# A change to a kernel

A Trainium2 kernel in raw Bass. Each change is traced through the code before it is run; then its result is given, and at the end why.

## The inputs

From the reference program:

~~~python
D_MODEL = 1024
BATCH = 1
SEQ = 512
DEPTH = 1
ROPE_THETA = 10000.0
NORM_EPS = 1e-6
GN_EPS = 1e-5
RET_HEADS = 4
RET_DK = 64
RET_DV = 128
RET_CHUNK = 128
NSA_HEADS = 8
NSA_KV_HEADS = 2
NSA_DK = 64
NSA_GROUP = NSA_HEADS // NSA_KV_HEADS
CMP_BLOCK = 32
CMP_STRIDE = 16
CMP_HID = 256
SLC_BLOCK = 64
SLC_TOPK = 16
SLC_LOCAL = 2
WINDOW = 512
NSA_QBLOCK = 128
SEL_BIG = 1e9
NEG = -1e30
D_RET = RET_HEADS * RET_DV
D_NSA = NSA_HEADS * NSA_DK
D_MIX = D_RET + D_NSA
RET_QK = RET_HEADS * RET_DK
NSA_KV = NSA_KV_HEADS * NSA_DK
NSA_GATES = 3 * NSA_HEADS
SPLITS = [RET_QK, RET_QK, D_RET, D_RET, D_NSA] + [NSA_KV] * 6 + [NSA_GATES]
IN_COLS = sum(SPLITS)
D_FF = 2816
CONV_WIDTH = 3
MIX_WIDTH = D_MODEL
HGRN_WIDTH = MIX_WIDTH // 2
CONV_WIDTH_2 = MIX_WIDTH - HGRN_WIDTH
HGRN_HEAD_DIM = 128
HGRN_HEADS = HGRN_WIDTH // HGRN_HEAD_DIM
CONV_GROUPS = 4
CONV_GROUP_DIM = CONV_WIDTH_2 // CONV_GROUPS
CONV_TAPS = 3
CHUNK = 64
IN_COLS_2 = 4 * HGRN_WIDTH + 3 * CONV_WIDTH_2
def setup_inputs(seed=0):
    out = dict(first_inputs(seed))
    for name, value in second_inputs(seed + 1).items():
        if name != "x":
            out[name + "_2"] = value
    return out
def setup_inputs(seed=0):
    import zlib
    import numpy as np
    out = dict(_drawn_inputs(seed))
    spreads = {}
    factors = {'ret_gn_w': 2.928,
     'cmp_k_pos': 44.85,
     'cmp_v_pos': 4.394,
     'norm_ffn_post': 3.514,
     'norm1_w_2': 6.204,
     'hgrn_onorm_w_2': 25.125,
     'conv_onorm_w_2': 64.0,
     'norm2_w_2': 22.139,
     'final_norm_w_2': 7.759}
    for name, (base, spread) in spreads.items():
        noise = np.random.default_rng([zlib.crc32(name.encode()), seed]).standard_normal(out[name].shape)
        drawn = base * np.exp(spread * noise) if base else spread * noise
        out[name] = __import__('jax').numpy.asarray(drawn.astype(out[name].dtype))
    for name, factor in factors.items():
        out[name] = (out[name] * factor).astype(out[name].dtype)
    return out
~~~

## The kernel

This version passes the check below. Parts that the changes do not touch are left out, as marked.

~~~python
from contextlib import ExitStack
import numpy as np
import concourse.bass as bass
from concourse import mybir
F32 = mybir.dt.float32
F32R = mybir.dt.float32r
U32 = mybir.dt.uint32
I32 = mybir.dt.int32
ACT = mybir.ActivationFunctionType
ALU = mybir.AluOpType
AX = mybir.AxisListType.X
P = 128
D = 1024
S = 512
NT = S // P
NK = D // P
# ... lines 17 to 19 left out
RQ, RK, RV, RG, NQ = 0, 256, 512, 1024, 1536
KCM, VCM, KSL, VSL, KWN, VWN, NG = 2048, 2176, 2304, 2432, 2560, 2688, 2816
IN_COLS = 2840
TAIL = IN_COLS - 5 * 512
RH, NH, GR = 4, 8, 2
DK = 64
# ... lines 26 to 41 left out
def constants():
# ... lines 43 to 53 left out
    cols["sin"] = s.reshape(NT, P, DK).transpose(1, 0, 2).reshape(P, -1)
# ... lines 55 to 69 left out
    decay = np.where(x >= 0, np.exp(np.log(gamma)[None, :, None] * np.maximum(x, 0)), 0.0) * DK ** -0.5
# ... lines 71 to 76 left out
CONST_COLS = [("ident", P), ("ones", P), ("cos", NT * DK), ("sin", NT * DK), ("ccos", DK), ("csin", DK),
# ... lines 78 to 86 left out
def build(nc, d):
    const_at, n_const = offsets(CONST_COLS)
    param_at, n_param = offsets(PARAM_COLS)
    with ExitStack() as ctx:
# ... lines 91 to 97 left out
        def sem(name):
            if name not in sems:
                sems[name] = ctx.enter_context(nc.semaphore(name))
            return sems[name]
# ... lines 102 to 105 left out
        HH, HL = HHr.bitcast(F32), HLr.bitcast(F32)
        RAW = sb("RAW", RING * CW)[:, :].rearrange("p (r n) -> p r n", r=RING)
# ... lines 108 to 113 left out
        A = sb("A", 22528)
        PS = ctx.enter_context(nc.psum_tensor("PS", [P, 8, 512], F32))
        def con(name):
            o, w = const_at[name]
            return CON[:, o:o + w]
# ... lines 119 to 121 left out
        used_misc = [0]
        def misc(n):
            used_misc[0] += n
            assert used_misc[0] <= 1024
            return MISC[:, used_misc[0] - n:used_misc[0]]
        ident = con("ident")
        sumsq, rstd = misc(4), misc(4)
# ... lines 129 to 135 stand in the diff
            after(eng, name)
        def after(eng, name):
            eng.wait_ge(sem("phase_ended"), 3 * (PHASE_ENDS.index(name) + 1))
        def link_for(eng, name):
            count = [0]
            def link(ins):
                count[0] += 1
                ins.then_inc(sem(name), 1)
                eng.wait_ge(sem(name), count[0])
# ... lines 145 to 155 left out
        def split_high(act, c, w=CW):
# ... lines 157 to 159 left out
            wait(act, "chunk_used", number(c, 1 - RING))
            nc.scalar.activation(WHr[:, slot(c), 0:w], RAW[:, slot(c), 0:w], ACT.Copy).then_inc(sem("high_done"), 1)
# ... lines 162 to 167 left out
        def mm3(out, L, R, first, last):
            nc.tensor.matmul(out, L[0], R[0], start=first, stop=False)
            nc.tensor.matmul(out, L[0], R[1], start=False, stop=False)
            return nc.tensor.matmul(out, L[1], R[0], start=False, stop=last)
# ... lines 172 to 174 left out
        def mm_t(pe, c, out, tag=None):
            pe.wait_ge(sem("low_done"), number(c, 1))
            wh = WHr[:, slot(c), :].rearrange("p (k n) -> p k n", k=NK)
            wl = WLr[:, slot(c), :].rearrange("p (k n) -> p k n", k=NK)
            for k in range(NK):
                tile_ready(pe, tag, k)
                last = mm3(out, (wh[:, k, :], wl[:, k, :]), (HHr[:, k, :], HLr[:, k, :]), k == 0, k == NK - 1)
            last.then_inc(sem("chunk_used"), 1)
        def mm_n2(pe, c, q, bank, w=512, tag=None):
            pe.wait_ge(sem("low_done"), number(c, 1))
            wh = WHr[:, slot(c), 0:2 * w].rearrange("p (k n) -> p k n", k=2)
            wl = WLr[:, slot(c), 0:2 * w].rearrange("p (k n) -> p k n", k=2)
            for kk in range(2):
                k = 2 * q + kk
                tile_ready(pe, tag, max(k, NT - 1))
                for t in range(NT):
                    ts = slice(t * P, (t + 1) * P)
                    last = mm3(PS[:, bank + t, 0:w], (HHr[:, k, ts], HLr[:, k, ts]), (wh[:, kk, :], wl[:, kk, :]),
                               k == 0, k == NK - 1)
            last.then_inc(sem("chunk_used"), 1)
        def mm_n1(pe, c, L, first, final):
            pe.wait_ge(sem("low_done"), number(c, 1))
            for t in range(NT):
                ts = slice(t * P, (t + 1) * P)
                for h in range(2):
                    hs = slice(h * 512, (h + 1) * 512)
                    last = mm3(PS[:, 2 * t + h, :], (L[0][:, ts], L[1][:, ts]),
# ... lines 202 to 210 left out
        def rms_act(act, link, src, tag, n=NT):
# ... lines 212 to 221 left out
        def rms_dve(dve, link, tag):
            dve.wait_ge(sem("rms_squares"), NORMS.index(tag) + 1)
            nc.vector.tensor_scalar(rstd, sumsq, 1.0 / D, EPS, ALU.mult, ALU.add).then_inc(sem("rms_mean"), 1)
            dve.wait_ge(sem("rms_root"), NORMS.index(tag) + 1)
            link(nc.vector.reciprocal(rstd, rstd))
        def turn_pe(pe, tag, src):
            for k in range(NK):
                for t in range(NT):
                    if k == 0 and src is XN:
                        pe.wait_ge(sem("rows_normed"), NT * ROWED.index(tag) + t + 1)
                    last = nc.tensor.transpose(PS[:, k, t * P:(t + 1) * P], src[:, t, k * P:(k + 1) * P], ident)
                last.then_inc(sem("tile_turned"), 1)
        def turn_dve(dve, link, tag, scale, bias=None, ready=None):
            for k in range(NK):
                n = NK * TURNS.index(tag) + k
                dve.wait_ge(sem("tile_turned"), n + 1)
                wait(dve, "tile_high", n - 1)
                sc = scale(k)
# ... lines 240 to 243 left out
                else:
                    ins = nc.vector.tensor_scalar(TMP[:, k % 2, :], PS[:, k, :], sc, bias(k), ALU.mult, ALU.add)
# ... lines 246 to 249 left out
        def turn_act(act, tag):
            for k in range(NK):
                act.wait_ge(sem("tile_scaled"), NK * TURNS.index(tag) + k + 1)
                nc.scalar.activation(HHr[:, k, :], TMP[:, k % 2, :], ACT.Copy).then_inc(sem("tile_high"), 1)
        def norm_turn(eng, who, tag, link=None, scale=None, bias=None):
# ... lines 255 to 257 left out
            elif who == "dve":
# ... lines 259 to 262 left out
                turn_dve(eng, link, tag, scale, bias)
# ... lines 264 to 267 left out
        def add_rows(eng, weigh):
            first = row_count[0]
            row_count[0] += NT
            for t in range(NT + 1):
                if t < NT:
                    weigh(t, XN[:, t, :].rearrange("p (a b) -> p a b", a=2)).then_inc(sem("rows_weighted"), 1)
                if t >= 1:
                    eng.wait_ge(sem("rows_weighted"), first + t)
                    nc.vector.tensor_tensor(X[:, t - 1, :], X[:, t - 1, :], XN[:, t - 1, :], ALU.add)\
# ... lines 277 to 279 left out
        def add_normed(eng, who, tag, link=None):
# ... lines 281 to 291 left out
        PJ = A[:, 0:NT * IN_COLS].rearrange("p (t n) -> p t n", t=NT)
        o1 = NT * IN_COLS
        Y = A[:, o1:o1 + 4096].rearrange("p (t n) -> p t n", t=NT)
        o2 = o1 + 4096
        R1 = over("HH", "HH_scratch", 0, 4096, F32)
        R2 = over("HL", "HL_scratch", 0, 4096, F32)
        RT = R1.rearrange("p (k t) -> p k t", k=8)
        QT = R2.rearrange("p (k t) -> p k t", k=8)
        KT = A[:, o2:o2 + 2048].rearrange("p (k t) -> p k t", k=4)
# ... lines 301 to 324 stand in the diff
        bn6, mv = misc(16 * 6), misc(32)
        DUP = R1[:, 0:2048].rearrange("p (w t g j x) -> p w t g j x", w=2, t=NT, g=2, j=2)
        BLK = R1[:, 2048:4096].rearrange("p (w k m) -> p w k m", w=2, k=16)
# ... lines 328 to 333 stand in the diff
        POS = W3[:, 4864:4896].rearrange("p (w k) -> p w k", w=2)
        KC = misc(192).rearrange("p (a n) -> p a n", a=3)
        KCT = misc(64)
        VBD = PJ[:, 0, RQ:RQ + 512].rearrange("p (g r n) -> p g r n", g=2, r=4)
        CT = [[PJ[:, 2 * w + g, RQ:RQ + 512] for g in range(2)] for w in range(2)]
        E4 = R1[:, 0:1024].rearrange("p (t h n) -> p t h n", t=NT, h=NH)
        PTC = R1[:, 1024:2048].rearrange("p (u t) -> p u t", u=8)
        mx4, z4 = misc(32), misc(32)
        gates = misc(NT * 24).rearrange("p (t g h) -> p t g h", t=NT, g=3)
        EX = W3[:, 0:1024].rearrange("p (r x) -> p r x", r=2)
        PT = W3[:, 1024:2048].rearrange("p (r x) -> p r x", r=2)
        OT = W3[:, 2048:3072].rearrange("p (r x) -> p r x", r=2)
# ... lines 346 to 357 left out
        MODROW = W3[:, 3072:4096]
# ... lines 359 to 389 left out
        STG = A[:, 0:16384].rearrange("p (r i t) -> p r i t", r=2, i=P)
# ... lines 391 to 398 left out
        X3 = R1.rearrange("p (t n) -> p t n", t=NT)
# ... lines 400 to 414 left out
        def _(sp):
            def load(c, src, w=CW):
                v = number(c, 1 - RING)
                wait(sp, "low_done", v)
                dst = RAW[:, slot(c), 0:w]
                if len(src.shape) == 3:
                    dst = dst.rearrange("p (a b) -> p a b", a=src.shape[1])
                sp.dma_start(dst, src).then_inc(sem(f"raw_landed{slot(c)}"), 16)
# ... lines 423 to 467 left out
        def _(pool):
# ... lines 469 to 480 left out
            for w in range(2):
                o = (KCM, VCM)[w]
                for t in range(NT):
                    src = PJ[:, t, o:o + 128].rearrange("p (g x) -> p g x", g=2).unsqueeze(2).to_broadcast([P, 2, 2, 64])
                    last = nc.gpsimd.tensor_copy(DUP[:, w, t], src)
# ... lines 486 to 489 left out
            for w in range(2):
                pool.wait_ge(sem("cmp_stored"), w + 1)
                for jj in range(2):
                    for g in range(2):
                        ps = slice(64 * jj, 64 * jj + 64)
                        for half in range(2):
                            src = CT[w][g][ps, :].rearrange("p (n k j) -> p k n j", k=8, j=2)[:, :, half:half + 31, jj]
                            last = nc.gpsimd.tensor_tensor(
                                BLK[ps, w, 8 * half:8 * half + 8, 32 * g:32 * g + 31], src,
                                POS[ps, w, 8 * half:8 * half + 8].unsqueeze(2).to_broadcast([64, 8, 31]), ALU.add)
# ... lines 500 to 508 left out
            def places_apart(t, i):
                pool.wait_ge(sem("eq_summed"), i + (4 * t + 1))
                p3 = PAB.rearrange("p s u -> p (s u)")[:, bass.ds(i * 64, 64)].rearrange("p (h k) -> p h k", k=TOPK).unsqueeze(3)
                it = con("iota")[:, 0:TOPK].unsqueeze(1).unsqueeze(1)
                nc.gpsimd.tensor_tensor(EQ, p3.to_broadcast([P, PH // 2, TOPK, TOPK]),
                                        it.to_broadcast([P, PH // 2, TOPK, TOPK]), ALU.subtract).then_inc(sem("eq_ready"), 1)
            def rows_apart(t, i, rs):
                for r in rs:
                    pool.wait_ge(sem("gm_ready"), i * 8 + (32 * t + 2 * r + 2))
                    rows = OHA[:, 8 * (r % 2):8 * (r % 2) + 8, :]
                    nums = LST[:, t % 2, 0, bass.ds(i * 32 + 8 * r, 8)].unsqueeze(2).to_broadcast([P, 8, P])
                    nc.gpsimd.tensor_tensor(rows, con("iota").unsqueeze(1).to_broadcast([P, 8, P]), nums,
# ... lines 521 to 543 left out
        def _(act):
# ... lines 545 to 551 left out
            for b in range(6):
                w = 512 if b < 5 else TAIL
                for q in range(4):
                    n = 4 * b + q + LEAD
                    split_high(act, (n, 0, 0), CW if n < 20 or n >= 24 else 2 * TAIL)
                act.wait_ge(sem("chunk_used"), 4 * b + 4)
# ... lines 558 to 572 stand in the diff
                    last = nc.scalar.activation(CT[w][g], PS[:, 2 * w + g, :], ACT.Copy)
                last.then_inc(sem("cmp_stored"), 1)
# ... lines 575 to 580 stand in the diff
            for w in range(2):
# ... lines 582 to 596 stand in the diff
                .then_inc(sem("ca_high"), 1)
            nc.scalar.activation(MASKr[:, 0, :], ident, ACT.Copy)
            nc.scalar.activation(MASKr[:, 1, :], con("causal"), ACT.Copy)
            act.wait_ge(sem("cmp_shifted"), 1)
            nc.scalar.activation(E4, E4, ACT.Exp).then_inc(sem("cmp_exp"), 1)
            act.wait_ge(sem("cmp_pt"), 1)
            for n in range(2):
                last = nc.scalar.activation(PTC[:, 4 * n:4 * n + 4, :], PS[:, 4 + n, :].rearrange("p (a b) -> p a b", a=4), ACT.Copy)
            last.then_inc(sem("cmp_pt_stored"), 1)
            barrier(act, "compressed attention")
            for s in range(len(units) + 1):
                if s < len(units):
# ... lines 609 to 611 left out
                    wait(act, "at_turned", s - 1)
# ... lines 613 to 615 left out
                if u >= 0 and u % 2 == 0:
                    w = (units[u][1] + 1) * P
                    act.wait_ge(sem("at_turned"), u + 1)
                    wait(act, "at_pv", u - 1)
                    nc.scalar.activation(PT[:, u % 2, 0:w], PS[:, 2 + u % 2, 0:w], ACT.Copy).then_inc(sem("at_stored0"), 1)
# ... lines 621 to 623 left out
                elif v in (0, 1, 3, 4) and k == NK:
                    act.wait_ge(sem("chunk_used"), FIRST["ada"] + NK * (v + 1))
                    wait(act, "mod_taken", v)
                    nc.scalar.activation(MODROW.rearrange("p (a b) -> p a b", a=2), PS[:, 6:8, :], ACT.Copy)\
                        .then_inc(sem("mod_row"), 1)
            barrier(act, "attention")
            turn_act(act, "mix")
            barrier(act, "turn")
# ... lines 632 to 635 left out
            nc.scalar.preload_act_table(ACT.Gelu_apprx_tanh)
            cu = FIRST["up"]
            with act.Fori(0, NF // 2) as i:
                for j in range(4):
# ... lines 640 to 642 left out
                    nc.scalar.activation(CV[:, j, :], PS[:, j, :], ACT.Copy,
                                         scale=ffc[:, i * 4 + j, 2:3]).then_inc(sem("up_tap"), 1)
                    if j % 2 == 1:
                        act.wait_ge(sem("up_conv"), i * 4 + j)
                        nc.scalar.activation(CV[:, j - 1, :], CV[:, j - 1, :], ACT.Gelu_apprx_tanh)\
                            .then_inc(sem("up_gelu"), 1)
            barrier(act, "up")
            for k in range(NF):
                if k == 0:
                    for m in range(3):
                        nc.scalar.activation(GSHr[:, m, :], GT[:, m, :], ACT.Copy).then_inc(sem("gt_high"), 1)
                c = FIRST["down"] + k
                split_high(act, (c + LEAD, 0, 0))
                if k + 3 < NF:
                    act.wait_ge(sem("chunk_used"), c)
                    nc.scalar.activation(GSHr[:, (k + 3) % 4, :], GT[:, k + 3, :], ACT.Copy)\
# ... lines 659 to 664 left out
            for m in range(24):
# ... lines 666 to 668 left out
                src = PS[:, m % 4, :]
                if kind == 0:
                    ins = nc.scalar.activation(HQ[:, n, :], src, ACT.Copy)
# ... lines 672 to 712 left out
            nc.scalar.activation(HHr[:, 4:8, :], CB, ACT.Copy).then_inc(sem("y2_high"), 1)
# ... lines 714 to 718 left out
            for m in range(17):
                if m < 16:
                    split_high(act, (c0 + m + LEAD, 0, 0))
                    act.wait_ge(sem("chunk_used"), c0 + m + 1)
                    wait(act, "keys_scored", m - 1)
                    nc.scalar.activation(QE[:, m % 2, :], PS[:, m % 4, :], ACT.Copy).then_inc(sem("query_stored"), 1)
                if m >= 1:
                    n = m - 1
                    act.wait_ge(sem("keys_scored"), n + 1)
                    nc.scalar.activation(SS[:, :, n, :], PS[:, 4 + n % 4, :].rearrange("p (t n) -> p t n", t=NT),
                                         ACT.Copy).then_inc(sem("scores_stored"), 1)
# ... lines 730 to 732 left out
            for s_ in range(NT + 2):
                for u in (2 * s_ - 4, 2 * s_ - 3):
                    if u < 0:
                        continue
                    def onehot(i, r):
# ... lines 738 to 741 left out
                        nc.scalar.activation(rows, rows, ACT.Relu, bias=1.0, scale=-1.0).then_inc(sem("rows_ready"), 1)
                    def store(i, qs):
                        for q in qs:
                            act.wait_ge(sem("gm_ready"), i * 4 + (16 * u + q + 5))
                            dst = STG[:, u % 2].rearrange("p i t -> p t i")[:, bass.ds(i * 16 + 4 * q, 4), :]
                            nc.scalar.activation(dst, PS[:, q, :].rearrange("p (t n) -> p t n", t=4), ACT.Copy)\
# ... lines 748 to 750 left out
                    wait(act, f"gates_written{u % 2}", 16 * (u // 2))
# ... lines 752 to 760 left out
                if 1 <= s_ <= NT:
                    act.wait_ge(sem("list_turned"), s_)
                    nc.scalar.activation(LST[:, (s_ - 1) % 2], PS[:, 4, 0:3 * P].rearrange("p (l t) -> p l t", l=3), ACT.Copy)\
# ... lines 764 to 774 left out
            def high(e, m, b):
                act.wait_ge(sem("w_done"), e + 3)
                nc.scalar.activation(WGTr[:, b, 0, m, :], WF[:, m % 2, :], ACT.Copy).then_inc(sem("w_high"), 1)
# ... lines 778 to 803 left out
        def _(dve):
            link = link_for(dve, "dve_step")
            for n in range(LEAD):
                split_low(dve, (n, 0, 0))
            dve.wait_ge(sem("param_landed"), 16)
            dve.wait_ge(sem("x_landed"), 16)
            norm_turn(dve, "dve", "pre1", link, lambda k: par("nmp", k, k + 1))
            for b in range(6):
# ... lines 812 to 820 stand in the diff
                w = S - j * P
                dve.wait_ge(sem("rt_scores"), u + 1)
                if j == 0:
                    wait(dve, "rt_out", h - 1)
                nc.vector.tensor_tensor(SR[:, h % 2, sr_at[j]:sr_at[j] + w], PS[:, u % 4, 0:w], DEC[:, h, 0:w],
                                        ALU.mult).then_inc(sem("rt_decayed"), 1)
            dve.wait_ge(sem("rt_out"), RH)
# ... lines 828 to 836 left out
            nc.vector.tensor_scalar(var, var, GN_EPS, None, ALU.add).then_inc(sem("gn_var"), 1)
            dve.wait_ge(sem("gn_root"), 1)
            link(nc.vector.reciprocal(var, var))
            for t in range(NT):
                for h in range(RH):
                    u = t * 4 + h
                    link(nc.vector.tensor_scalar(Y[:, t, h * P:(h + 1) * P], PS[:, 4 + t, h * P:(h + 1) * P],
                                                 mv[:, 2 * u:2 * u + 1], mv[:, 2 * u + 1:2 * u + 2],
                                                 ALU.subtract, ALU.mult))
                link(nc.vector.tensor_tensor(Y[:, t, 0:512], Y[:, t, 0:512], PJ[:, t, RG:RG + 512], ALU.mult))
            for w in range(2):
                dve.wait_ge(sem("blk_high"), w + 1)
                nc.vector.tensor_tensor(BLLr[:, w], BLK[:, w], BLH[:, w], ALU.subtract).then_inc(sem("blk_low"), 1)
# ... lines 850 to 855 stand in the diff
                    link(nc.vector.tensor_copy(KC[0:64, 0, :], src))
                    nc.vector.tensor_tensor(KC[0:64, 1, :], KC[0:64, 0, :], con("ccos")[0:64, :], ALU.mult)
                    nc.vector.tensor_tensor(KC[0:64, 2, 0:32], KC[0:64, 0, 32:64], con("csin")[0:64, 0:32], ALU.mult)
                    link(nc.vector.tensor_tensor(KC[0:64, 2, 32:64], KC[0:64, 0, 0:32], con("csin")[0:64, 32:64], ALU.mult))
                    nc.vector.tensor_tensor(KC[0:64, 0, :], KC[0:64, 1, :], KC[0:64, 2, :], ALU.add)\
                        .then_inc(sem("kc_roped"), 1)
                    dve.wait_ge(sem("kct_ready"), 1)
                    nc.vector.tensor_copy(KCT[0:64, :], PS[0:64, 5, 0:64]).then_inc(sem("kct_stored"), 1)
                else:
                    dve.wait_ge(sem("vc_ready"), 1)
                    for g in range(2):
                        last = nc.vector.tensor_tensor(
                            VBD[:, g], PS[:, 6 + g, 0:64].unsqueeze(1).to_broadcast([P, 4, 64]),
                            con("four").unsqueeze(2).to_broadcast([P, 4, 64]), ALU.mult)
                    link(last)
            barrier(dve, "compression")
            dve.wait_ge(sem("ca_high"), 1)
            nc.vector.tensor_tensor(CABr[:, 1], CA.unsqueeze(2).to_broadcast([P, NK, P]), CAB[:, 0], ALU.subtract)\
# ... lines 874 to 876 left out
            ok = con("cmp_ok").rearrange("p (t n) -> p t n", t=NT)
            no = con("cmp_no").rearrange("p (t n) -> p t n", t=NT)
            for t in range(NT):
                last = nc.vector.tensor_tensor(E4[:, t], sc[:, t], ok[:, t].unsqueeze(1).to_broadcast([P, NH, 32]), ALU.mult)
            link(last)
            for t in range(NT):
                last = nc.vector.tensor_tensor(E4[:, t], E4[:, t], no[:, t].unsqueeze(1).to_broadcast([P, NH, 32]), ALU.add)
# ... lines 884 to 886 left out
            nc.vector.tensor_tensor(E4f, E4f, mx4.unsqueeze(2).to_broadcast([P, 32, 32]), ALU.subtract)\
                .then_inc(sem("cmp_shifted"), 1)
            dve.wait_ge(sem("cmp_exp"), 1)
            for t in range(NT):
                last = nc.vector.tensor_tensor(E4[:, t], E4[:, t], ok[:, t].unsqueeze(1).to_broadcast([P, NH, 32]), ALU.mult)
            link(last)
            link(nc.vector.tensor_reduce(z4, E4f, AX, ALU.add))
            link(nc.vector.tensor_scalar(z4, z4, 1e-30, None, ALU.max))
            link(nc.vector.reciprocal(z4, z4))
            nc.vector.tensor_tensor(E4f, E4f, z4.unsqueeze(2).to_broadcast([P, 32, 32]), ALU.mult)\
                .then_inc(sem("cmp_probs"), 1)
            dve.wait_ge(sem("cmp_out"), 1)
            for t in range(NT):
                last = nc.vector.tensor_tensor(
                    Y[:, t, 512:1024].rearrange("p (h n) -> p h n", h=NH), PS[:, t, :].rearrange("p (h n) -> p h n", h=NH),
                    gates[:, t, 0, :].unsqueeze(2).to_broadcast([P, NH, DK]), ALU.mult)
            link(last)
            barrier(dve, "compressed attention")
            for s in range(len(units) + 2):
# ... lines 906 to 912 left out
                if 0 <= u < len(units) and u % 2 == 1:
                    w = (units[u][1] + 1) * P
                    dve.wait_ge(sem("at_turned"), u + 1)
                    wait(dve, "at_pv", u - 1)
# ... lines 917 to 921 left out
                elif v < 6 and k == NK and v % 3 == 2:
# ... lines 923 to 925 left out
                    nc.vector.tensor_tensor(g2, g2, PS[:, 6:8, :], ALU.add).then_inc(sem("mod_taken"), 1)
# ... lines 927 to 949 left out
            barrier(dve, "attention")
            turn_dve(dve, link, "mix", lambda k: par("gn", k, k + 1) if k < 4 else None)
            barrier(dve, "turn")
# ... lines 953 to 959 left out
            with dve.Fori(0, NF // 2) as i:
                for j in range(4):
                    split_low(dve, (cu + j + LEAD, i, 4))
                    dve.wait_ge(sem("up_tap"), i * 4 + (j + 1))
                    nc.vector.scalar_tensor_tensor(CV[:, j, 1:], PS[:, j, 0:S - 1], ffc[:, i * 4 + j, 1:2], CV[:, j, 1:],
                                                   ALU.mult, ALU.add).then_inc(sem("up_mid"), 1)
                    dve.wait_ge(sem("up_mid"), i * 4 + (j + 1))
                    nc.vector.scalar_tensor_tensor(CV[:, j, 2:], PS[:, j, 0:S - 2], ffc[:, i * 4 + j, 0:1], CV[:, j, 2:],
                                                   ALU.mult, ALU.add).then_inc(sem("up_conv"), 1)
# ... lines 969 to 1016 left out
            nc.vector.tensor_scalar(CC, PS[:, 0:4, :], 1.0 / P, EPS, ALU.mult, ALU.add).then_inc(sem("cv_mean"), 1)
# ... lines 1018 to 1042 left out
            for n, m in enumerate(LEVELS):
# ... lines 1044 to 1049 left out
                wait(dve, "lv_scores", 4 * n)
# ... lines 1051 to 1077 left out
            nc.vector.tensor_scalar(SC9, PS[:, 4:8, :], 1.0 / P, EPS, ALU.mult, ALU.add).then_inc(sem("o_mean"), 1)
# ... lines 1079 to 1124 left out
            def summed(t, i):
# ... lines 1126 to 1131 left out
                nc.vector.tensor_reduce(N12[:, t % 2].rearrange("p s u -> p (s u)")[:, bass.ds(i * 64, 64)],
                                        EQ.rearrange("p h k a -> p (h k) a"), AX, ALU.add).then_inc(sem("eq_summed"), 1)
# ... lines 1134 to 1142 left out
            for s_ in range(NT + 2):
                if s_ < NT:
                    wait(dve, "list_turned", s_ - 1)
                if s_ >= 2:
                    dve.wait_ge(sem("list_stored"), s_ - 1)
                def turn(i):
# ... lines 1149 to 1157 left out
                if s_ < NT:
                    for i in range(4):
                        turn(i)
                else:
                    with dve.Fori(0, 4) as i:
                        turn(i)
                if 1 <= s_ <= NT:
# ... lines 1165 to 1167 left out
                    link(nc.vector.tensor_reduce(zg, BV[:, t % 2], AX, ALU.add))
                    link(nc.vector.reciprocal(zg, zg))
                    nc.vector.tensor_tensor(BV[:, t % 2], BV[:, t % 2], zg.unsqueeze(2).to_broadcast([P, PH, TOPK]),
                                            ALU.mult).then_inc(sem("list_ready"), 1)
                if s_ < NT:
                    link(nc.vector.tensor_copy(zs8, BV[:, s_ % 2, :, 0]))
                    nc.vector.tensor_tensor(BV[:, s_ % 2], BV[:, s_ % 2], zs8.unsqueeze(2).to_broadcast([P, PH, TOPK]),
# ... lines 1175 to 1186 left out
            def step(c, g8, b, u, v):
                n = 0
                for half in range(2):
# ... lines 1190 to 1201 left out
                    if v:
# ... lines 1203 to 1206 left out
                        for t in range(NT):
                            acc = YA[:, t, half * 512:(half + 1) * 512]
                            last = nc.vector.tensor_tensor(acc, acc, PS[:, t, :], ALU.add)
# ... lines 1210 to 1215 left out
            for t in range(NT):
                dve.wait_ge(sem("rows_weighted"), 3 * NT + t + 1)
                nc.vector.tensor_tensor(X[:, t, :], YA[:, t, :], X3[:, t, :], ALU.add).then_inc(sem("rows_added"), 1)
# ... lines 1219 to 1225 left out
        def _(pe):
            pe.wait_ge(sem("const_landed"), 16)
            norm_turn(pe, "pe", "pre1")
            for b in range(6):
                w = 512 if b < 5 else TAIL
                wait(pe, "proj_stored", b - 1)
# ... lines 1232 to 1245 stand in the diff
                    for j in range(t + 1):
                        o = sr_at[j] + (t - j) * P
                        last = nc.tensor.matmul(PS[:, 4 + t, h * P:(h + 1) * P], SR[:, h % 2, o:o + P],
                                                PJ[:, j, RV + h * P:RV + (h + 1) * P], start=(j == 0), stop=(j == t))
                last.then_inc(sem("rt_out"), 1)
            for h in range(RH):
                for j in range(NT):
                    u = 4 * h + j
                    wait(pe, "rt_decayed", u - 3)
                    nc.tensor.matmul(PS[:, u % 4, 0:S - j * P], RT[0:64, 4 + h, j * P:(j + 1) * P],
                                     RT[0:64, h, j * P:S], start=True, stop=True).then_inc(sem("rt_scores"), 1)
                if h >= 1:
                    rt_out(h - 1)
            rt_out(RH - 1)
            for w in range(2):
                pe.wait_ge(sem("cmp_dup"), w + 1)
                for g in range(2):
                    for t in range(NT):
# ... lines 1264 to 1269 stand in the diff
                    c = (FIRST["cmp"] + 4 * w + q, 0, 0)
                    pe.wait_ge(sem("low_done"), number(c, 1))
                    wh = WHr[:, slot(c), :].rearrange("p (k n) -> p k n", k=4)
# ... lines 1273 to 1288 stand in the diff
                                            start=(f == 0), stop=(f == 1))
            last.then_inc(sem("vc_ready"), 1)
            pe.wait_ge(sem("kc_roped"), 1)
            nc.tensor.transpose(PS[0:64, 5, 0:64], KC[0:64, 0, :], ident[0:64, 0:64]).then_inc(sem("kct_ready"), 1)
            barrier(pe, "compression")
            for t in range(NT):
                for h in range(NH):
                    g = h // 4
                    last = nc.tensor.matmul(PS[:, t, 32 * h:32 * h + 32], QT[0:64, h, t * P:(t + 1) * P],
                                            KCT[0:64, 32 * g:32 * g + 32], start=True, stop=True)
            last.then_inc(sem("cs_ready"), 1)
            pe.wait_ge(sem("cmp_probs"), 1)
            for t in range(NT):
                for g in range(2):
                    u = 2 * t + g
                    last = nc.tensor.transpose(PS[:, 4 + u // 4, (u % 4) * P:(u % 4 + 1) * P],
                                               E4[:, t, 4 * g:4 * g + 4, :].rearrange("p h n -> p (h n)"), ident)
# ... lines 1306 to 1312 left out
            barrier(pe, "compressed attention")
            pe.wait_ge(sem("ca_low"), 1)
            for s in range(len(units) + 2):
                if s < len(units):
                    b, t, h = units[s]
                    wait(pe, "at_exp", s - 1)
                    nc.tensor.matmul(PS[:, s % 2, 0:(t + 1) * P], QT[0:64, h, t * P:(t + 1) * P],
                                     KT[0:64, 2 * b + h // 4, 0:(t + 1) * P], start=True, stop=False)
# ... lines 1321 to 1323 left out
                if v < 6 and k < NK:
                    if k == 0:
                        wait(pe, "mod_taken", v)
                    c = (FIRST["ada"] + NK * v + k, 0, 0)
                    pe.wait_ge(sem("low_done"), number(c, 1))
                    for half in range(2):
                        hs = slice(half * 512, (half + 1) * 512)
                        last = mm3(PS[:, 6 + half, :], (CABr[:, 0, k, :], CABr[:, 1, k, :]),
                                   (WHr[:, slot(c), hs], WLr[:, slot(c), hs]), k == 0, k == NK - 1)
                    last.then_inc(sem("chunk_used"), 1)
                elif v < 6 and k == NK + 1 and v % 3 < 2:
                    pe.wait_ge(sem("mod_row"), v - v // 3 + 1)
                    for n in range(NK):
                        last = nc.tensor.matmul(PS[:, 6, n:n + 1], MODROW[:, n * P:(n + 1) * P], ident[:, 0:1],
# ... lines 1338 to 1340 left out
                if 0 <= u < len(units):
# ... lines 1342 to 1346 left out
                    for j in range(t + 1):
                        last = nc.tensor.transpose(PS[:, 2 + u % 2, j * P:(j + 1) * P], EX[:, u % 2, j * P:(j + 1) * P], ident)
                    last.then_inc(sem("at_turned"), 1)
                u = s - 2
                if u >= 0:
# ... lines 1352 to 1354 left out
                    if h == 0:
                        wait(pe, "at_taken", n - 1)
                    o = (VSL, VWN)[b] + 64 * (h // 4)
                    for j in range(t + 1):
                        last = nc.tensor.matmul(PS[:, 4 + n % 2, h * DK:(h + 1) * DK], PT[:, u % 2, j * P:(j + 1) * P],
                                                PJ[:, j, o:o + DK], start=(j == 0), stop=(j == t))
                    last.then_inc(sem("at_pv"), 1)
            barrier(pe, "attention")
            turn_pe(pe, "mix", Y)
            barrier(pe, "turn")
# ... lines 1365 to 1383 left out
            for m in range(24):
                wait(pe, "p2_stored", m - 3)
# ... lines 1386 to 1394 left out
            for n in range(8):
# ... lines 1396 to 1398 left out
                for h in range(4):
                    wait(pe, "lv_taken", 4 * (n - 2) + h + 1)
# ... lines 1401 to 1418 left out
            for c in range(4):
                wait(pe, "state_ready", c)
# ... lines 1421 to 1436 left out
            for m in range(17):
                if m < 16:
                    wait(pe, "query_stored", m - 3)
                    mm_t(pe, (c0 + m, 0, 0), PS[:, m % 4, :], "pre4" if m == 0 else None)
                if m >= 1:
                    n = m - 1
                    pe.wait_ge(sem("query_stored"), n + 1)
                    wait(pe, "scores_stored", n - 3)
# ... lines 1445 to 1450 left out
            for s_ in range(1, NT + 2):
# ... lines 1452 to 1463 left out
                if s_ <= NT:
                    t = s_ - 1
                    pe.wait_ge(sem("list_ready"), t + 1)
                    wait(pe, "list_stored", t)
# ... lines 1468 to 1554 left out
~~~

## The check

Each version is built for the chip and then run in the instruction-level simulator with its race detector on. The run must end, and the outputs must be finite and agree with the reference within bounds. A version can fail by a data race, a semaphore race, a deadlock, NaN or inf, wrong values, a read of memory that it has not written, or a refusal by the build. The simulator fills memory that was never written with NaN and refuses most reads of bytes that still belong to an earlier tile.

## Change 1, to the kernel above

~~~diff
--- before.py
+++ after.py
@@ -129,7 +129,7 @@
         def wait(eng, s, v):
             if not (isinstance(v, int) and v <= 0):
                 eng.wait_ge(sem(s), v)
-        PHASE_ENDS = ["projection", "rope", "compression", "compressed attention", "attention", "turn",
+        PHASE_ENDS = ["projection", "compression", "compressed attention", "attention", "turn",
                       "up", "win2", "convolution", "levels", "states", "queries", "gates", "experts"]
         def barrier(eng, name):
             eng.drain().then_inc(sem("phase_ended"), 1)
@@ -301,24 +301,29 @@
         o3 = o2 + 2048
         W3 = A[:, o3:22528]
         assert 22528 - o3 >= 4608
+        def head_bank(n):
+            return n if n < 8 else 2 + n % 2
         ROPED = [(RQ + 64 * h) for h in range(8)] + [NQ + 64 * h for h in range(8)] + \
                 [KSL, KSL + 64, KWN, KWN + 64]
-        def bc(ap, shape):
-            return ap.to_broadcast(shape)
-        def rope_dve(link):
-            for t in range(NT):
-                for o, n in ((RQ, 8), (NQ, 8), (KSL, 2), (KWN, 2)):
-                    src = PJ[:, t, o:o + n * DK].rearrange("p (h x) -> p h x", x=DK)
-                    c = con("cos")[:, t * DK:(t + 1) * DK].unsqueeze(1).to_broadcast([P, n, DK])
-                    s = con("sin")[:, t * DK:(t + 1) * DK].unsqueeze(1)
-                    a = R1[:, 0:n * DK].rearrange("p (h x) -> p h x", x=DK)
-                    b = R2[:, 0:n * DK].rearrange("p (h x) -> p h x", x=DK)
-                    nc.vector.tensor_tensor(a, src, c, ALU.mult)
-                    nc.vector.tensor_tensor(b[:, :, 0:32], src[:, :, 32:64],
-                                            s[:, :, 0:32].to_broadcast([P, n, 32]), ALU.mult)
-                    link(nc.vector.tensor_tensor(b[:, :, 32:64], src[:, :, 0:32],
-                                                 s[:, :, 32:64].to_broadcast([P, n, 32]), ALU.mult))
-                    link(nc.vector.tensor_tensor(src, a, b, ALU.add))
+        def rope(link, o, n):
+            for t in range(NT):
+                src = PJ[:, t, o:o + n * DK].rearrange("p (h x) -> p h x", x=DK)
+                c = con("cos")[:, t * DK:(t + 1) * DK].unsqueeze(1).to_broadcast([P, n, DK])
+                s = con("sin")[:, t * DK:(t + 1) * DK].unsqueeze(1)
+                a = W3[:, 2048:2048 + n * DK].rearrange("p (h x) -> p h x", x=DK)
+                b = W3[:, 2560:2560 + n * DK].rearrange("p (h x) -> p h x", x=DK)
+                nc.vector.tensor_tensor(a, src, c, ALU.mult)
+                nc.vector.tensor_tensor(b[:, :, 0:32], src[:, :, 32:64], s[:, :, 0:32].to_broadcast([P, n, 32]), ALU.mult)
+                link(nc.vector.tensor_tensor(b[:, :, 32:64], src[:, :, 0:32],
+                                             s[:, :, 32:64].to_broadcast([P, n, 32]), ALU.mult))
+                last = nc.vector.tensor_tensor(src, a, b, ALU.add)
+                if t < NT - 1:
+                    link(last)
+            last.then_inc(sem("roped"), 1)
+            dve_roped[0] += 1
+            nc.vector.wait_ge(sem("roped"), dve_roped[0])
+        dve_roped = [0]
+        ROPES = {0: (RQ, 8), 3: (NQ, 8), 4: (KSL, 2), 5: (KWN, 2)}
         DEC = W3[:, 0:2048].rearrange("p (h x) -> p h x", h=RH)
         SR = W3[:, 2048:2048 + 2 * 1280].rearrange("p (r x) -> p r x", r=2)
         sr_at = [0, 512, 896, 1152]
@@ -328,6 +333,7 @@
         BLHr = over("A", "BLH", o3, 2048, F32R).rearrange("p (w k m) -> p w k m", w=2, k=16)
         BLLr = over("A", "BLL", o3 + 2048, 2048, F32R).rearrange("p (w k m) -> p w k m", w=2, k=16)
         BLH = BLHr.bitcast(F32)
+        HT = DUP.rearrange("p w t g j x -> p (w t g j x)")[:, 0:512].rearrange("p (w n) -> p w n", w=2)
         HID = W3[:, 4096:4608].rearrange("p (f g r n) -> p f g r n", f=2, g=2, r=4)
         HIDK = misc(128).rearrange("p (f m) -> p f m", f=2)
         W2 = W3[:, 4608:4864].rearrange("p (w f n) -> p w f n", w=2, f=2)
@@ -558,15 +564,17 @@
                 for t in range(NT):
                     last = nc.scalar.activation(PJ[:, t, b * 512:b * 512 + w], PS[:, 4 * (b % 2) + t, 0:w], ACT.Copy)
                 last.then_inc(sem("proj_stored"), 1)
+                if b == 3:
+                    nc.scalar.activation(PJ[:, :, RG:RG + 512], PJ[:, :, RG:RG + 512], ACT.Silu)
             barrier(act, "projection")
             nc.scalar.activation(gates.rearrange("p t g h -> p t (g h)"), PJ[:, :, NG:NG + 24], ACT.Sigmoid)
-            link(nc.scalar.activation(PJ[:, :, RG:RG + 512], PJ[:, :, RG:RG + 512], ACT.Silu))
-            barrier(act, "rope")
-            for n in range(20):
-                act.wait_ge(sem("head_turned"), n + 1)
-                dst = RT[0:64, n, :] if n < 8 else QT[0:64, n - 8, :] if n < 16 else KT[0:64, n - 16, :]
-                nc.scalar.activation(dst, PS[0:64, n % 8, :], ACT.Copy,
-                                     scale=DK ** -0.5 if 8 <= n < 16 else 1.0).then_inc(sem("head_stored"), 1)
+            def store_heads(ns):
+                for n in ns:
+                    act.wait_ge(sem("head_turned"), n + 1)
+                    dst = RT[0:64, n, :] if n < 8 else QT[0:64, n - 8, :] if n < 16 else KT[0:64, n - 16, :]
+                    nc.scalar.activation(dst, PS[0:64, head_bank(n), :], ACT.Copy,
+                                         scale=DK ** -0.5 if 8 <= n < 16 else 1.0).then_inc(sem("head_stored"), 1)
+            store_heads(range(8))
             for w in range(2):
                 act.wait_ge(sem("cmp_turned"), w + 1)
                 for g in range(2):
@@ -575,6 +583,7 @@
             act.wait_ge(sem("gn_var"), 1)
             nc.scalar.activation(mv.rearrange("p (u s) -> p u s", s=2)[:, :, 1], mv.rearrange("p (u s) -> p u s", s=2)[:, :, 1],
                                  ACT.Sqrt).then_inc(sem("gn_root"), 1)
+            store_heads(range(8, 20))
             for w in range(2):
                 act.wait_ge(sem("blk_ready"), w + 1)
                 nc.scalar.activation(BLHr[:, w], BLK[:, w], ACT.Copy).then_inc(sem("blk_high"), 1)
@@ -582,15 +591,7 @@
                 for q in range(4):
                     split_high(act, (FIRST["cmp"] + 4 * w + q + LEAD, 0, 0))
                 act.wait_ge(sem("chunk_used"), FIRST["cmp"] + 4 * w + 4)
-                for f in range(2):
-                    for g in range(2):
-                        src = PS[:, 2 * w + f, 32 * g:32 * g + 32]
-                        if w == 0:
-                            last = nc.scalar.activation(HIDK[:, f, 32 * g:32 * g + 32], src, ACT.Gelu_apprx_tanh)
-                        else:
-                            last = nc.scalar.activation(HID[:, f, g], src.unsqueeze(1).to_broadcast([P, 4, 32]),
-                                                        ACT.Gelu_apprx_tanh)
-                last.then_inc(sem("hid_gelu"), 1)
+                nc.scalar.activation(HT[0:64, w, :], PS[0:64, w, 0:256], ACT.Gelu_apprx_tanh).then_inc(sem("hid_gelu"), 1)
             barrier(act, "compression")
             link(nc.scalar.activation(CA, par("c"), ACT.Silu))
             nc.scalar.activation(CABr[:, 0], CA.unsqueeze(2).to_broadcast([P, NK, P]), ACT.Copy)\
@@ -812,9 +813,11 @@
                 for q in range(4):
                     n = 4 * b + q + LEAD
                     split_low(dve, (n, 0, 0), CW if n < 20 or n >= 24 else 2 * TAIL)
+                if b - 1 in ROPES:
+                    dve.wait_ge(sem("proj_stored"), b)
+                    rope(link, *ROPES[b - 1])
             barrier(dve, "projection")
-            rope_dve(link)
-            barrier(dve, "rope")
+            rope(link, *ROPES[5])
             dve.wait_ge(sem("decay_landed"), 16)
             for u in range(4 * RH):
                 h, j = u // 4, u % 4
@@ -850,6 +853,15 @@
             for q in range(8):
                 split_low(dve, (FIRST["cmp"] + q + LEAD, 0, 0))
             for w in range(2):
+                dve.wait_ge(sem("hid_turned"), w + 1)
+                for f in range(2):
+                    if w == 0:
+                        last = nc.vector.tensor_copy(HIDK[:, f, :], PS[:, 2, 64 * f:64 * f + 64])
+                    for g in range(2):
+                        if w == 1:
+                            src = PS[:, 3, 64 * f + 32 * g:64 * f + 32 * g + 32]
+                            last = nc.vector.tensor_copy(HID[:, f, g], src.unsqueeze(1).to_broadcast([P, 4, 32]))
+                last.then_inc(sem("hid_stored"), 1)
                 if w == 0:
                     dve.wait_ge(sem("kc_ready"), 1)
                     src = PS[0:64, 4, 0:64]
@@ -1232,14 +1244,17 @@
                 for q in range(4):
                     mm_n2(pe, (4 * b + q, 0, 0), q, 4 * (b % 2), w, "pre1" if b == 0 else None)
             barrier(pe, "projection")
-            barrier(pe, "rope")
-            for n in range(20):
-                wait(pe, "head_stored", n - 7)
-                o = ROPED[n]
-                for t in range(NT):
-                    last = nc.tensor.transpose(PS[0:64, n % 8, t * P:(t + 1) * P], PJ[:, t, o:o + DK], ident)
-                last.then_inc(sem("head_turned"), 1)
-            pe.wait_ge(sem("head_stored"), 20)
+            def turn_heads(ns):
+                for n in ns:
+                    wait(pe, "head_stored", n - 7 if n < 8 else n - 1)
+                    o = ROPED[n]
+                    if n >= 18:
+                        pe.wait_ge(sem("roped"), len(ROPES))
+                    for t in range(NT):
+                        last = nc.tensor.transpose(PS[0:64, head_bank(n), t * P:(t + 1) * P], PJ[:, t, o:o + DK], ident)
+                    last.then_inc(sem("head_turned"), 1)
+            turn_heads(range(8))
+            pe.wait_ge(sem("head_stored"), 8)
             def rt_out(h):
                 pe.wait_ge(sem("rt_decayed"), 4 * h + 4)
                 for t in range(NT):
@@ -1264,6 +1279,8 @@
                         last = nc.tensor.transpose(PS[:, 2 * w + g, t * P:(t + 1) * P],
                                                    DUP[:, w, t, g].rearrange("p j x -> p (j x)"), ident)
                 last.then_inc(sem("cmp_turned"), 1)
+            pe.wait_ge(sem("cmp_stored"), 2)
+            turn_heads(range(8, 20))
             for w in range(2):
                 pe.wait_ge(sem("blk_low"), w + 1)
                 for q in range(4):
@@ -1273,16 +1290,21 @@
                     wl = WLr[:, slot(c), :].rearrange("p (k n) -> p k n", k=4)
                     for kk in range(4):
                         k = 4 * q + kk
-                        for f in range(2):
-                            fs = slice(f * P, (f + 1) * P)
-                            last = mm3(PS[:, 2 * w + f, 0:64], (wh[:, kk, fs], wl[:, kk, fs]),
-                                       (BLHr[:, w, k, :], BLLr[:, w, k, :]), k == 0, k == 15)
+                        last = mm3(PS[0:64, w, 0:256], (BLHr[:, w, k, :], BLLr[:, w, k, :]),
+                                   (wh[:, kk, :], wl[:, kk, :]), k == 0, k == 15)
                     last.then_inc(sem("chunk_used"), 1)
-            pe.wait_ge(sem("hid_gelu"), 1)
+            pe.wait_ge(sem("head_stored"), 20)
+            for w in range(2):
+                pe.wait_ge(sem("hid_gelu"), w + 1)
+                for f in range(2):
+                    last = nc.tensor.transpose(PS[:, 2 + w, 64 * f:64 * f + 64], HT[0:64, w, f * P:(f + 1) * P],
+                                               ident[0:64, 0:64])
+                last.then_inc(sem("hid_turned"), 1)
+            pe.wait_ge(sem("hid_stored"), 1)
             for f in range(2):
                 last = nc.tensor.matmul(PS[0:64, 4, 0:64], HIDK[:, f, :], W2[:, 0, f, :], start=(f == 0), stop=(f == 1))
             last.then_inc(sem("kc_ready"), 1)
-            pe.wait_ge(sem("hid_gelu"), 2)
+            pe.wait_ge(sem("hid_stored"), 2)
             for g in range(2):
                 for f in range(2):
                     last = nc.tensor.matmul(PS[:, 6 + g, 0:64], HID[:, f, g].rearrange("p r n -> p (r n)"), W2[:, 1, f, :],
~~~

### Trace

1. Inventory, in diff order.
 - `PHASE_ENDS` loses "rope".
 - New `head_bank`. `rope(link, o, n)` uses scratch `W3[:, 2048:3072]` and semaphore `roped`. `ROPES` has keys 0, 3, 4, 5.
 - `HT` is laid on `DUP` columns 0:512.
 - ACT: Silu of `RG` moves into the projection loop at b == 3. Head stores split into 0..7 and 8..19. The Gelu now writes `HT[0:64, w, :]` from bank w.
 - DVE: rope runs inside the projection loop, with one call after the barrier. New `hid_turned` wait, copies to `HIDK`/`HID`, `hid_stored` increment.
 - PE: heads split in two groups. Hidden-layer matmul transposed into `PS[0:64, w, 0:256]`. New transposes into banks 2 and 3. `hid_stored` waits replace the `hid_gelu` ones.

2. Phase count. The removed barrier was called once each by ACT, DVE and PE, and all three calls go with the list entry. `after` waits for 3 × (index + 1), so "projection" is 3 and "compression" is 6. The counts stay consistent on the printed lines.

3. Rope in the projection loop: can DVE rotate columns not yet stored? At b = 1 it waits `proj_stored` 1 and handles 0:512, chunk 0. At b = 4 it waits 4 and handles 1536:2048, chunk 3. At b = 5 it waits 5 and handles 2304:2432, inside chunk 4 (2048:2560). `KWN` at 2560 is in chunk 5 and follows the barrier. Each range is stored first. Each wait needs only chunks up to 4b-1, whose low parts DVE has already issued, so no cycle arises here.

4. Rope scratch. `a` and `b` occupy W3 2048:2560 and 2560:3072, above `DEC` (0:2048). They overlap `SR`, which DVE writes later. Each add is waited on, by `link` for t < 3 and by `roped` for t = 3, before the scratch is rewritten. `HH`/`HL` can no longer serve as scratch since the projection matmuls read them, and the new code does not use them. This closes.

5. Silu at b == 3 reads RG = 1024:1536, stored by ACT itself at b = 2. Is that write known complete? The in-between wait is `chunk_used` 16. PE reaches it only after `low_done` for chunk 15, which follows that chunk's high split on ACT. With `LEAD` below 4, chunk 15 is split in ACT's b = 3 trip, after the b = 2 stores; ScalarE's queue is strict FIFO by the Trainium skill's PSUM page. The chain then covers the write. `LEAD` is on a line left out, so this stays a possible concern only.

6. Heads and banks. Heads 0..7 use banks 0..7 once. For n ≥ 8 the banks are 2 and 3, and `wait(pe, "head_stored", n - 1)` covers head n-2: n = 10 waits 9, so head 8 has left bank 2; n = 19 waits 18. Before that PE waits `cmp_stored` 2, so banks 2 and 3 no longer hold compression transposes. DVE at that time reads banks 4..7 for the group norm, which are different banks. Heads 18 and 19 wait `roped` 4 = `len(ROPES)`, met by DVE's fourth call. ACT stores 0..7, then CT, then waits `gn_var`, then stores 8..19; `gn_var` needs only `rt_out` 4, issued earlier by PE. No hang here.

7. `CT` overlays PJ columns 0:512, which heads 8..19 do not read. `QT` is written later than before, into HL, whose projection readers ended at the barrier. Closed.

8. New matmul: stationary `BLHr[:, w, k, :]` is [128, 64], moving `wh[:, kk, :]` is [128, 256], output [64, 256] in one bank. w = 0 uses bank 0 and w = 1 bank 1, so ACT's Gelu on bank 0 does not meet PE's bank 1 writes. `HT` lies on `DUP`, whose last readers are the transposes behind `cmp_turned` 2, already waited for by ACT. The transposes of [64, 128] with `ident[0:64, 0:64]` give [128, 64] in banks 2 and 3, after `head_stored` 20. Operands are legal.

9. Compression tail on PE, in order: wait `hid_gelu` 1, transposes, inc `hid_turned` to 1; wait `hid_gelu` 2, transposes, inc to 2; wait `hid_stored` 1; matmul, `kc_ready` 1; wait `hid_stored` 2; V matmuls, `vc_ready` 1; wait `kc_roped` 1; transpose, `kct_ready` 1. ACT supplies both `hid_gelu` increments without needing DVE's copies, so PE reaches `pe.wait_ge(sem("hid_stored"), 2)` once DVE has done its first copy.

10. The same tail on DVE. w = 0: wait `hid_turned` 1, copy `HIDK`, `hid_stored` becomes 1. Still inside w = 0, the kept branch waits `kc_ready` 1, ropes KC, incs `kc_roped`, then runs `dve.wait_ge(sem("kct_ready"), 1)` and copies `KCT`. Only then does w = 1 begin, with its wait on `hid_turned` 2 and the second `last.then_inc(sem("hid_stored"), 1)`.

11. Can both advance? PE stands at `hid_stored` ≥ 2 with the value 1. The second increment lies on DVE behind `kct_ready` 1. `kct_ready` is incremented by `nc.tensor.transpose(PS[0:64, 5, 0:64], KC[0:64, 0, :], ...)`, which on PE comes after the `hid_stored` 2 wait, the V matmuls and the `kc_roped` wait. DVE therefore stands at `kct_ready` ≥ 1 with the value 0. Each waits on the other's later instruction. Before the change PE's wait at that place was `hid_gelu` 2, supplied by ACT, so DVE's early `kct_ready` wait was harmless.

12. Could another increment break it? `hid_stored` is a new name, incremented only in DVE's loop, once per w. Every printed increment of `kct_ready` is the one PE transpose. No engine reorders past its own semaphore waits here: PE's pull-ahead of weight loads, as the Trainium skill describes it, leaves matmuls in program order, and that transpose is itself such a matmul. ACT meanwhile sits at the compression barrier and supplies nothing.

13. Weighing. The Silu ordering is only possible and depends on an unprinted `LEAD`, most likely closed. The cycle PE `hid_stored` 2 ↔ DVE `kct_ready` 1 holds on every schedule, from printed lines alone. The forecast is that the run stops in the compression phase with PE and DVE waiting on each other.

Verdict before the run: it deadlocks (chance of passing: 3 in 100).

### Result

The version deadlocked.

~~~text
DeadlockException: Deadlock detected!
simulate(): machine quiescent with 38 timeline(s) still parked — deadlock:
  core 0 I-1363: parked on SemWait { wait: SyncWait { sync_type: semaphore, id: 110, ant_name: Some("phase_ended"), wait_mode: sem_ge_imm, wait_value: Some(6), wait_reg: None }, receive_overhead_ns: 8 }
  core 0 I-15403: parked on SemWait { wait: SyncWait { sync_type: semaphore, id: 104, ant_name: Some("low_done"), wait_mode: sem_ge_reg, wait_value: None, wait_reg: Some("SP_tmp_184") }, receive_overhead_ns: 0 }
  core 0 I-4187: parked on SemWait { wait: SyncWait { sync_type: semaphore, id: 216, ant_name: Some("kct_ready"), wait_mode: sem_ge_imm, wait_value: Some(1), wait_reg: None }, receive_overhead_ns: 7 }
[cut]
~~~

## Trying a fix

Steps 9 to 11 found this fault. The line parked on `kct_ready` with wait value 1 is DVE's; the line with `phase_ended` 6 is an engine behind the compression barrier, and `low_done` is SP's. PE's transpose must come ahead of its `hid_stored` 2 wait.

~~~diff
--- before.py
+++ after.py
@@ -1305,4 +1305,6 @@
                 last = nc.tensor.matmul(PS[0:64, 4, 0:64], HIDK[:, f, :], W2[:, 0, f, :], start=(f == 0), stop=(f == 1))
             last.then_inc(sem("kc_ready"), 1)
+            pe.wait_ge(sem("kc_roped"), 1)
+            nc.tensor.transpose(PS[0:64, 5, 0:64], KC[0:64, 0, :], ident[0:64, 0:64]).then_inc(sem("kct_ready"), 1)
             pe.wait_ge(sem("hid_stored"), 2)
             for g in range(2):
@@ -1311,6 +1313,4 @@
                                             start=(f == 0), stop=(f == 1))
             last.then_inc(sem("vc_ready"), 1)
-            pe.wait_ge(sem("kc_roped"), 1)
-            nc.tensor.transpose(PS[0:64, 5, 0:64], KC[0:64, 0, :], ident[0:64, 0:64]).then_inc(sem("kct_ready"), 1)
             barrier(pe, "compression")
             for t in range(NT):
~~~

After `kc_ready`, DVE reaches `kc_roped` without PE's later work, PE answers with `kct_ready`, and DVE goes on to the second `hid_stored`. Counts stay the same. Bank 5 is free: its group-norm reads precede `blk_low`, and the V matmuls use banks 6 and 7. What remains is a fault that the deadlock hid, in the transposed hidden layer or behind left-out lines such as `LEAD`; the printed lines show none. Chance of passing: 87 in 100.

The patched version passed the check.

The run confirms the cure: the compression phase ends and the outputs agree; the patched version was not run on a chip. Given DVE's order, the move adds no order that is not already there. The V matmuls now follow the `kc_roped` wait, but they need `hid_stored` 2, which DVE increments only after passing `kct_ready`, itself behind `kc_roped`. The "must" above is too strong: doing DVE's second round of copies, with its `hid_stored` increment, ahead of its `kct_ready` wait would break the cycle too (not run), since `hid_turned` 2 needs nothing that DVE does after `hid_stored` 1.

## Why change 1 failed

The deciding rule comes from the code: each engine runs its own stream in order past its waits, and an increment that stands behind a wait cannot help to satisfy that wait. Before the change PE waited there for `hid_gelu` 2, which ACT supplied without DVE having to pass `kct_ready`. A chip would hang too (not run): the debugging page of the Trainium skill lists unsatisfiable semaphore waits as a cause of hangs.

The trace in hindsight. Steps 10 and 11 decided it, with the right cause. Step 5 rested on the left-out `LEAD`; the patched version keeps the Silu line and passed, which settles that doubt in the simulator.

To carry over. When a change adds a wait, or changes which engine supplies the increment that a wait needs, write the instruction orders of the engines involved side by side and check that the awaited increment does not itself stand, directly or through other engines, behind a wait that only a later instruction of the waiting engine can satisfy.
